# A change to a kernel

A Trainium2 kernel in Tile. Each change is traced through the code before it is run; then its result is given, and at the end why.

## The inputs

From the reference program:

~~~python
D_MODEL = 1024
BATCH = 1
SEQ = 512
DEPTH = 2
CONV_CH = 512
N_HEADS = 8
HEAD_DIM = 64
ATTN_CH = N_HEADS * HEAD_DIM
D_MIX = CONV_CH + ATTN_CH
D_IN = 2 * CONV_CH + 3 * ATTN_CH
CONV_K = 31
GRID_W = 64
WIN_R = 8
WIN_C = 16
Q_CB = 16
N_CB = GRID_W // Q_CB
BAND_C = Q_CB + WIN_C
D_FF = 2816
N_EXPERTS = 8
TOP_K = 2
D_FF_EXPERT = 3584
MOE_BLK = 128
N_DENSE = (DEPTH + 1) // 2
N_MOE = DEPTH // 2
D_PLE = 256
LN_EPS = 1e-5
DEEPNORM_ALPHA = (2.0 * DEPTH) ** 0.25
DEEPNORM_BETA = (8.0 * DEPTH) ** -0.25
kernel_name = "hybrid_conformer_natten_moe_deepnorm_encoder"
_drawn_inputs = setup_inputs
def setup_inputs(seed: int = 0) -> dict:
    key = jax.random.key(seed)
    ks = jax.random.split(key, 32)
    f32 = jnp.float32
    nrm = lambda k, shape, s: jax.random.normal(k, shape, f32) * s
    gain = lambda k, shape: 1.0 + 0.02 * jax.random.normal(k, shape, f32)
    return {
        "x": jax.random.normal(ks[0], (BATCH, SEQ, D_MODEL), f32),
        "p": jax.random.normal(ks[1], (DEPTH, BATCH, SEQ, D_PLE), f32),
        "ln_in_g": gain(ks[2], (D_MODEL,)),
        "ln_in_b": nrm(ks[3], (D_MODEL,), 0.02),
        "w_in": nrm(ks[4], (DEPTH, D_MODEL, D_IN), D_MODEL ** -0.5),
        "b_in": nrm(ks[5], (DEPTH, D_IN), 0.02),
        "conv_w": nrm(ks[6], (DEPTH, CONV_K, CONV_CH), CONV_K ** -0.5),
        "conv_b": nrm(ks[7], (DEPTH, CONV_CH), 0.02),
        "conv_ln_g": gain(ks[8], (DEPTH, CONV_CH)),
        "conv_ln_b": nrm(ks[9], (DEPTH, CONV_CH), 0.02),
        "rpb": nrm(ks[10], (DEPTH, N_HEADS, 2 * WIN_R - 1, 2 * WIN_C - 1), 0.02),
        "w_out": nrm(ks[11], (DEPTH, D_MIX, D_MODEL), D_MIX ** -0.5 * DEEPNORM_BETA),
        "b_out": nrm(ks[12], (DEPTH, D_MODEL), 0.02),
        "ln1_g": gain(ks[13], (DEPTH, D_MODEL)),
        "ln1_b": nrm(ks[14], (DEPTH, D_MODEL), 0.02),
        "ffn_w1": nrm(ks[15], (N_DENSE, D_MODEL, D_FF), D_MODEL ** -0.5),
        "ffn_w3": nrm(ks[16], (N_DENSE, D_MODEL, D_FF), D_MODEL ** -0.5),
        "ffn_w2": nrm(ks[17], (N_DENSE, D_FF, D_MODEL), D_FF ** -0.5 * DEEPNORM_BETA),
        "w_router": nrm(ks[18], (N_MOE, D_MODEL, N_EXPERTS), D_MODEL ** -0.5),
        "moe_w1": nrm(ks[19], (N_MOE, N_EXPERTS, D_MODEL, D_FF_EXPERT), D_MODEL ** -0.5),
        "moe_w3": nrm(ks[20], (N_MOE, N_EXPERTS, D_MODEL, D_FF_EXPERT), D_MODEL ** -0.5),
        "moe_w2": nrm(ks[21], (N_MOE, N_EXPERTS, D_FF_EXPERT, D_MODEL), D_FF_EXPERT ** -0.5 * DEEPNORM_BETA),
        "ple_w": nrm(ks[22], (DEPTH, D_PLE, D_MODEL), D_PLE ** -0.5 * DEEPNORM_BETA),
        "ple_gate_w": nrm(ks[23], (DEPTH, D_MODEL, D_MODEL), D_MODEL ** -0.5),
        "ple_gate_b": nrm(ks[24], (DEPTH, D_MODEL), 0.02),
        "ln2_g": gain(ks[25], (DEPTH, D_MODEL)),
        "ln2_b": nrm(ks[26], (DEPTH, D_MODEL), 0.02),
    }
def setup_inputs(seed=0):
    import zlib
    import numpy as np
    out = dict(_drawn_inputs(seed))
    spreads = {}
    factors = {'b_in': 6.306,
     'conv_b': 4.451,
     'conv_ln_g': 4.884,
     'conv_ln_b': 6.48,
     'rpb': 52.245,
     'ple_gate_b': 24.908,
     'b_out': 3.021}
    for name, (base, spread) in spreads.items():
        noise = np.random.default_rng([zlib.crc32(name.encode()), seed]).standard_normal(out[name].shape)
        drawn = base * np.exp(spread * noise) if base else spread * noise
        out[name] = __import__('jax').numpy.asarray(drawn.astype(out[name].dtype))
    for name, factor in factors.items():
        out[name] = (out[name] * factor).astype(out[name].dtype)
    return out
~~~

## The kernel

This version passes the check below. Parts that the changes do not touch are left out, as marked.

~~~python
from contextlib import ExitStack
import numpy as np
import concourse.bass as bass
import concourse.tile as tile
from concourse import mybir
from concourse._compat import with_exitstack
from concourse.masks import make_identity
F32 = mybir.dt.float32
F32R = mybir.dt.float32r
F16 = mybir.dt.float16
I32 = mybir.dt.int32
U32 = mybir.dt.uint32
AF = mybir.ActivationFunctionType
OP = mybir.AluOpType
AX = mybir.AxisListType
PSUM = bass.MemoryType.PSUM
DRAM = bass.MemoryType.DRAM
P = 128
T = 512
TB = T // P
D = 1024
KD = D // P
DEPTH = 2
CH = 512
CB = CH // P
NH = 8
# ... lines 27 to 31 left out
NCB = GW // QC
# ... lines 33 to 36 left out
NE = 8
FE = 3584
EPS = 1e-5
ALPHA = (2.0 * DEPTH) ** 0.25
NEG = -1.0e30
C_BIN, C_CW, C_CB, C_CG, C_CLB, C_L1G, C_L1B, C_L2G, C_L2B, C_N = 0, 20, 144, 148, 152, 156, 164, 172, 180, 188
# ... lines 43 to 45 left out
def encoder_kernel(ctx: ExitStack, tc: tile.TileContext, A: dict, out: bass.AP, dbg=None):
# ... lines 47 to 49 left out
    const = ctx.enter_context(tc.tile_pool(name="const", bufs=1))
    small = ctx.enter_context(tc.tile_pool(name="small", bufs=4))
    res = ctx.enter_context(tc.tile_pool(name="res", bufs=1))
# ... lines 53 to 55 left out
    def mm_tile(shape=None):
        return psum.tile(shape or [P, 512], F32, tag="mm", name="mm", bufs=6)
    def tp_tile(shape=None):
        return psum.tile(shape or [P, 4, P], F32, tag="tp", name="tp", bufs=2)
    R = [res.tile([P, D], F32, name=f"R{t}") for t in range(TB)]
    for tb in range(TB):
        nc.sync.dma_start(R[tb], A["x"][0, tb * P:(tb + 1) * P, :])
    cols = const.tile([P, DEPTH * C_N + 16], F32, name="cols")
# ... lines 64 to 70 left out
    def col(i, base, k=0):
        c = i * C_N + base + k
        return cols[:, c:c + 1]
    def bcast_row(dst, row):
        n = row.shape[-1]
        nc.sync.dma_start(dst, bass.AP(tensor=row.tensor, offset=row.offset, ap=[[0, P], [1, n]]))
    def split(hi, lo, src, eng=None):
        nc.scalar.activation(hi, src, AF.Copy)
        (eng or nc.vector).tensor_tensor(lo, src, hi.bitcast(F32), op=OP.subtract)
    def mm3(o, lh, ll, rh, rl, start, stop):
        nc.tensor.matmul(o, lhsT=lh, rhs=rh, start=start, stop=False)
        nc.tensor.matmul(o, lhsT=lh, rhs=rl, start=False, stop=False)
        nc.tensor.matmul(o, lhsT=ll, rhs=rh, start=False, stop=stop)
    dense = ExitStack()
    whl = dense.enter_context(tc.tile_pool(name="whl", bufs=3))
    tpool = dense.enter_context(tc.tile_pool(name="tpool", bufs=4))
    def unit():
        return tpool.tile([P, 2, 4, T], F32R, tag="T", name="T")
    def kslice(w, r0, nk, c0, n):
        return w[r0:r0 + nk * P, c0:c0 + n].rearrange("(k p) c -> p k c", p=P)
    class Stream:
        def __init__(self):
            self.specs, self.ready = [], []
        def add(self, a, b, *pieces):
            self.specs.append((a, b, pieces))
        def issue(self, eng=None):
            if not self.specs:
                return
            a, b, pieces = self.specs.pop(0)
            raw = wraw.tile([P, 2048], F32, tag="raw", name="raw")[:, :a * b].rearrange("p (a b) -> p a b", b=b)
            n = b // len(pieces)
            for q, src in enumerate(pieces):
                nc.sync.dma_start(raw[:, :, q * n:(q + 1) * n], src)
            hi = whl.tile([P, 2048], F32R, tag="hi", name="hi")[:, :a * b].rearrange("p (a b) -> p a b", b=b)
            lo = whl.tile([P, 2048], F32R, tag="lo", name="lo")[:, :a * b].rearrange("p (a b) -> p a b", b=b)
            split(hi, lo, raw, eng)
            self.ready.append((hi, lo))
        def next(self):
            return self.ready.pop(0)
    st = Stream()
    FG = ((0, 8), (8, 8), (16, 6))
    for i in range(DEPTH):
        w = A["w_in"][i]
        for h in range(2):
            st.add(4, 512, kslice(w, h * 512, 4, 2048, 512))
        for c in range(4):
            st.add(KD, 256, kslice(w, 0, KD, c * P, P), kslice(w, 0, KD, CH + c * P, P))
            st.add(KD, 256, kslice(w, 0, KD, 1024 + c * P, P), kslice(w, 0, KD, 1536 + c * P, P))
        for ch in range(2):
            for r0 in (512, 0):
                st.add(4, 512, kslice(A["w_out"][i], r0, 4, ch * 512, 512))
        for ch in range(2):
            for h in range(2):
                st.add(4, 512, kslice(A["ple_gate_w"][i], h * 512, 4, ch * 512, 512))
        if i % 2 == 0:
            for f0, nf in FG:
                for f in range(f0, f0 + nf):
                    st.add(KD, 256, kslice(A["ffn_w1"][0], 0, KD, f * P, P), kslice(A["ffn_w3"][0], 0, KD, f * P, P))
                for ch in range(2):
# ... lines 130 to 140 stand in the diff
                nc.vector.bn_stats(s6[:, h], x[:, h * 512:(h + 1) * 512])
            mv = small.tile([P, 2], F32, name="mv")
            nc.vector.bn_aggr(mv, s6)
            ve = small.tile([P, 1], F32, name="ve")
            nc.vector.tensor_scalar(ve, mv[:, 1:2], EPS, None, op0=OP.add)
            rs = small.tile([P, 1], F32, name="rs")
# ... lines 147 to 190 stand in the diff
        for k in range(nk):
            mm3(ps, uh[:, k0 + k, ts], ul[:, k0 + k, ts], w[0][:, k], w[1][:, k], start and k == 0, stop and k == nk - 1)
# ... lines 193 to 199 stand in the diff
            for tb in range(TB):
                if h == 0 and tb == TB - 1 and middle is not None:
                    middle()
                tok_block(pss[tb], tb, hT[h], 0, 4, w, h == 0, h == 1)
# ... lines 204 to 210 stand in the diff
            ap = es.enter_context(tc.tile_pool(name=f"attn{i}", bufs=1))
            vd = dram.tile([T, CH], F32, name=f"vd{i}")
            vb = ap.tile([P, CH], F32, name="vb", tag="u", bufs=3)
            bcast_row(vb, A["b_in"][i, 2048:2560])
            for tb in range(TB):
                vt = ap.tile([P, CH], F32, name="vt", tag="w2k", bufs=4)
                nc.vector.tensor_tensor(vt, vps[tb], vb, op=OP.add)
                nc.sync.dma_start(vd[tb * P:(tb + 1) * P, :], vt)
# ... lines 219 to 224 stand in the diff
            ma_h, ma_l = mixa[:, 0], mixa[:, 1]
            def load_v(hp):
                v = ap.tile([P, NCB, 2, P], F32, name="v", bufs=2)
                for j in range(NCB):
                    for ih in range(2):
                        src = vd[:, :].rearrange("(r c) n -> r c n", c=GW)[ih * 4:ih * 4 + 4, BAND0[j]:BAND0[j] + BAND, hp * P:(hp + 1) * P]
                        nc.sync.dma_start(v[:, j, ih], src)
                vb_hp[hp] = v
            class Tile:
                pass
            def load_bias(t):
                t.E = ap.tile([P, 2, 256], F32, name="E", bufs=2)
                nc.sync.dma_start(t.E, A["bias"][i, t.hp, t.j])
            def stage_a(t):
                q, k = qk[t.hp]
                kv = k.rearrange("p (r c) -> p r c", c=GW)
                ss = mm_tile([P, 2, 256])
                t.S = ap.tile([P, 2, 256], F32, name="S", bufs=3)
                mx = small.tile([P, 2], F32, name="mx")
                sm = small.tile([P, 2], F32, name="sm")
                for s in range(2):
# ... lines 246 to 251 stand in the diff
                nc.vector.tensor_scalar(nm, mx, -1.0, None, op0=OP.mult)
                for s in range(2):
                    nc.scalar.activation(t.S[:, s], t.S[:, s], AF.Exp, bias=nm[:, s:s + 1], accum_out=sm[:, s:s + 1])
                t.sm = sm
            def stage_b(t):
                pt = tp_tile()
                for s in range(2):
                    for ih in range(2):
                        nc.tensor.transpose(pt[:, 2 * s + ih], t.S[:, s, ih * P:(ih + 1) * P], ident)
                t.pT = ap.tile([P, 4, P], F32, name="pT", bufs=2)
                nc.scalar.activation(t.pT, pt, AF.Copy)
                t.rc = small.tile([P, 2], F32, name="rc")
                nc.vector.reciprocal(t.rc, t.sm)
            def stage_c(t):
                po = mm_tile([P, 2, 64])
                for s in range(2):
                    for ih in range(2):
                        nc.tensor.matmul(po[:, s], lhsT=t.pT[:, 2 * s + ih], rhs=vb_hp[t.hp][:, t.j, ih, s * 64:(s + 1) * 64],
                                         start=ih == 0, stop=ih == 1)
                t.o = ap.tile([P, 2, 64], F32, name="o", bufs=2)
                nc.vector.tensor_tensor(t.o, po, t.rc[:, :, None].to_broadcast([P, 2, 64]), op=OP.mult)
            def stage_d(t):
                pt = tp_tile([P, P])
                nc.tensor.transpose(pt, t.o.rearrange("p a b -> p (a b)"), ident)
                pv = pt.rearrange("p (r c) -> p r c", c=QC)
                mh = ma_h[:, t.hp].rearrange("p (r c) -> p r c", c=GW)[:, :, t.j * QC:(t.j + 1) * QC]
                ml = ma_l[:, t.hp].rearrange("p (r c) -> p r c", c=GW)[:, :, t.j * QC:(t.j + 1) * QC]
                nc.scalar.activation(mh, pv, AF.Copy)
                nc.vector.tensor_tensor(ml, pv, mh.bitcast(F32), op=OP.subtract)
            def slot(main=None, light=False):
                for t in list(pipe):
                    t.age += 1
                    if t.age == 2:
                        stage_b(t)
                    elif t.age == 3:
                        stage_c(t)
# ... lines 288 to 294 stand in the diff
                    if taps_p:
                        taps_p.pop(0)()
                if main is not None:
                    main()
                if ready:
                    t = ready.pop(0)
                    stage_a(t)
                    pipe.append(t)
                    t.age = 0
                    if ready:
                        load_bias(ready[0])
            def hblock(w, c0, evac):
                o = mm_tile()
                def half(h):
                    def f():
                        th, tl = hT[h][:, 0], hT[h][:, 1]
                        for q in range(4):
                            k = 4 * h + q
                            mm3(o, w[0][:, k, c0:c0 + P], w[1][:, k, c0:c0 + P], th[:, q], tl[:, q], k == 0, k == KD - 1)
# ... lines 314 to 316 left out
                for h in range(2):
                    slot(half(h), light=c0 == 0)
            def glu(cb):
                w = st.next()
                st.issue(nc.gpsimd)
                at = ap.tile([P, T], F32, name="at", tag="w2k", bufs=4)
                tg = ap.tile([P, T], F32, name="tg", tag="w2k", bufs=4)
                u = ap.tile([P, T + 30], F32, name="u", tag="u", bufs=3)
                nc.gpsimd.memset(u[:, :15], 0.0)
                nc.gpsimd.memset(u[:, T + 15:], 0.0)
                hblock(w, 0, lambda o: nc.scalar.activation(at, o, AF.Identity, scale=0.5, bias=hbias[:, cb:cb + 1]))
                hblock(w, P, lambda o: nc.scalar.activation(tg, o, AF.Tanh, scale=0.5, bias=hbias[:, 4 + cb:5 + cb]))
                nc.vector.scalar_tensor_tensor(out=u[:, 15:T + 15], in0=tg, scalar=1.0, in1=at, op0=OP.add, op1=OP.mult)
                y = acc[cb]
                cw = lambda t: col(i, C_CW, cb * KW + t)
# ... lines 332 to 344 stand in the diff
                w = st.next()
                st.issue(nc.gpsimd if hp < 3 else None)
                load_v(hp)
                q = ap.tile([P, T], F32, name="q", bufs=1)
                k = ap.tile([P, T], F32, name="k", bufs=1)
                hblock(w, 0, lambda o: nc.vector.tensor_scalar(
                    q.rearrange("p (j r c) -> p r j c", r=ROWS, c=QC), o.rearrange("p (r j c) -> p r j c", r=ROWS, c=QC),
                    col(i, C_BIN, 8 + hp), 0.125, op0=OP.add, op1=OP.mult))
                hblock(w, P, lambda o: nc.scalar.activation(k, o, AF.Identity, bias=col(i, C_BIN, 12 + hp)))
                qk[hp] = (q, k)
                for j in range(NCB):
# ... lines 356 to 359 left out
                    ready.append(t)
# ... lines 361 to 363 left out
            wo = [st.next()]
            pso = [[None] * TB, [None] * TB]
            def part(ch, tbs, hps):
                def f():
                    for tb in tbs:
                        if pso[ch][tb] is None:
                            pso[ch][tb] = mm_tile()
                        ts = slice(tb * P, (tb + 1) * P)
                        for hp in hps:
                            mm3(pso[ch][tb], ma_h[:, hp, ts], ma_l[:, hp, ts], wo[ch][0][:, hp], wo[ch][1][:, hp], hp == 0, False)
                return f
            for hp in range(3):
                slot(part(0, (0, 1), (hp,)))
            while ready or pipe:
# ... lines 378 to 383 stand in the diff
            for cb in range(CB):
                nc.tensor.matmul(pm, lhsT=onesm, rhs=acc[cb], start=cb == 0, stop=cb == CB - 1)
            pvr = tp_tile([P, 4])
            sqs = []
            for cb in range(CB):
                nc.vector.tensor_tensor(acc[cb], acc[cb], pm, op=OP.subtract)
                sq = ap.tile([P, T], F32, name="sq", tag="w2k", bufs=4)
                nc.scalar.activation(sq, acc[cb], AF.Square)
                sqs.append(sq)
            part(0, (0, 1), (3,))()
            part(0, (2, 3), (0,))()
            for tb in range(TB):
                for cb in range(CB):
                    nc.tensor.matmul(pvr[:, tb:tb + 1], lhsT=sqs[cb][:, tb * P:(tb + 1) * P], rhs=onesm[:, :1],
                                     start=cb == 0, stop=cb == CB - 1)
            ve = small.tile([P, 4], F32, name="ve4")
            nc.vector.tensor_scalar(ve, pvr, EPS, None, op0=OP.add)
            rs = small.tile([P, 4], F32, name="rs4")
            nc.gpsimd.tensor_tensor(rs, ve, neghalf, op=OP.pow)
            part(0, (2,), (1, 2, 3))()
            pr = tp_tile([P, T])
            for tb in range(TB):
                nc.tensor.matmul(pr[:, tb * P:(tb + 1) * P], lhsT=rs[:, tb:tb + 1].to_broadcast([P, P]), rhs=ident,
                                 start=True, stop=True)
            st.issue()
            wc = st.next()
            part(0, (3,), (1, 2, 3))()
            for cb in range(CB):
                nc.vector.tensor_tensor(acc[cb], acc[cb], pr, op=OP.mult)
                nc.scalar.activation(acc[cb], acc[cb], AF.Silu, scale=col(i, C_CG, cb), bias=col(i, C_CLB, cb))
                nc.scalar.activation(mh[:, cb], acc[cb], AF.Copy)
                nc.vector.tensor_tensor(ml[:, cb], acc[cb], mh[:, cb].bitcast(F32), op=OP.subtract)
            wo.append(st.next())
            st.issue()
            part(1, (0, 1), range(4))()
            for tb in range(TB):
                tok_block(pso[0][tb], tb, mixc, 0, 4, wc, False, True)
                add_res(0, tb, pso[0][tb])
            wc = st.next()
# ... lines 423 to 428 left out
    def add_res(ch, tb, ps):
        x = R[tb][:, ch * 512:(ch + 1) * 512]
        nc.vector.tensor_tensor(x, x, ps, op=OP.add)
    class Ple:
        def __init__(self, work, i, hT):
            self.work, self.i, self.hT = work, i, hT
            pr = work.tile([P, TB, DPLE], F32, name="pr", tag="w4k", bufs=2)
            nc.sync.dma_start(pr, A["p"][i, 0].rearrange("(t p) c -> p t c", p=P))
            self.u = work.tile([P, 2, 4, T], F32R, name="U", tag="U", bufs=1)
            self.pT, self.wp = self.u[:, :, 0:2], self.u[:, :, 2:4]
            for k in range(2):
                pt = tp_tile()
                for tb in range(TB):
                    nc.tensor.transpose(pt[:, tb], pr[:, tb, k * P:(k + 1) * P], ident)
                v = pt.rearrange("p a b -> p (a b)")
                nc.scalar.activation(self.pT[:, 0, k], v, AF.Copy)
                nc.vector.tensor_tensor(self.pT[:, 1, k], v, self.pT[:, 0, k].bitcast(F32), op=OP.subtract)
            self.gb = work.tile([P, D], F32, name="gb", tag="bo", bufs=1)
            bcast_row(self.gb, A["ple_gate_b"][i])
        def half(self, ch):
# ... lines 449 to 467 stand in the diff
            gs = [unit() for _ in range((nf + 3) // 4)]
            for f in range(f0, f0 + nf):
                w = st.next()
                ps = []
                for s in range(2):
                    o = mm_tile()
                    for k in range(KD):
                        th, tl = hT[k // 4][:, 0], hT[k // 4][:, 1]
                        mm3(o, w[0][:, k, s * P:(s + 1) * P], w[1][:, k, s * P:(s + 1) * P], th[:, k % 4], tl[:, k % 4], k == 0, k == KD - 1)
                    ps.append(o)
                    if s == 0:
                        st.issue()
                gu = gs[(f - f0) // 4]
                gh, gl = gu[:, 0, (f - f0) % 4], gu[:, 1, (f - f0) % 4]
                s1 = work.tile([P, T], F32, name="s1", tag="w2k", bufs=3)
                nc.scalar.activation(s1, ps[0], AF.Silu)
                nc.vector.tensor_tensor(s1, s1, ps[1], op=OP.mult)
                nc.scalar.activation(gh, s1, AF.Copy)
                nc.vector.tensor_tensor(gl, s1, gh.bitcast(F32), op=OP.subtract)
            for ch in range(2):
                if f0 == 16 and ch == 1:
                    break
                pss = [mm_tile() for _ in range(TB)]
                nchunk = (nf + 3) // 4
                for c in range(nchunk):
                    w = st.next()
                    for tb in range(TB):
                        tok_block(pss[tb], tb, gs[c], 0, min(4, nf - 4 * c), w, c == 0, c == nchunk - 1)
                        if tb == 0:
                            st.issue()
                for tb in range(TB):
                    add_res(ch, tb, pss[tb])
        w = pair_chunks()
        def block(tb):
            ps = mm_tile()
# ... lines 503 to 509 stand in the diff
            nc.sync.dma_start(out[tb * P:(tb + 1) * P, :], R[tb])
# ... lines 511 to 521 stand in the diff
    arm = const.tile([P, NE], I32, name="arm")
    first = const.tile([P, NE], I32, name="first")
# ... lines 524 to 530 stand in the diff
            lg = mm_tile([P, NE])
            ts = slice(tb * P, (tb + 1) * P)
            for k in range(KD):
                for s in range(2):
                    nc.tensor.matmul(lg, lhsT=hT[k // 4][:, s, k % 4, ts].bitcast(F32), rhs=wr[:, k], start=k == 0 and s == 0,
                                     stop=k == KD - 1 and s == 1)
            ls = rt.tile([P, NE], F32, name="ls", bufs=2)
            nc.vector.tensor_copy(ls, lg)
            v8 = rt.tile([P, 8], F32, name="v8", bufs=2)
            nc.vector.max(v8, ls)
            i8 = rt.tile([P, 8], U32, name="i8", bufs=2)
# ... lines 542 to 551 stand in the diff
            es = rt.tile([P, 1], F32, name="es", bufs=2)
            nc.scalar.activation(ed, ed, AF.Exp, accum_out=es)
            er = rt.tile([P, 1], F32, name="er", bufs=2)
            nc.vector.reciprocal(er, es)
            nc.vector.tensor_scalar(gate[:, tb], ed, er, None, op0=OP.mult)
            sels.append(sel)
            ohs.append(oh)
        for tb in range(TB):
            pp = mm_tile([P, NE])
            for b in range(tb + 1):
                nc.tensor.matmul(pp, lhsT=before if b == tb else ones, rhs=sels[b], start=b == 0, stop=b == tb)
            pos = rt.tile([P, NE], F32, name="pos", bufs=4)
            nc.vector.tensor_scalar(pos, pp, 1.0, None, op0=OP.add)
            nc.vector.tensor_tensor(slot[:, tb], pos, sels[tb], op=OP.mult)
            nc.vector.tensor_scalar(slot[:, tb], slot[:, tb], -1.0, None, op0=OP.add)
            poss.append(pos)
        pc = mm_tile([P, NE])
        for b in range(TB):
            nc.tensor.matmul(pc, lhsT=ones, rhs=sels[b], start=b == 0, stop=b == TB - 1)
        cnt = rt.tile([P, NE], F32, name="cnt")
        nc.vector.tensor_copy(cnt, pc)
        af = rt.tile([P, NE], F32, name="af")
        nc.vector.tensor_scalar(af, cnt, float(NV[0]), None, op0=OP.is_gt)
        for n in NV[1:-1]:
            nc.vector.scalar_tensor_tensor(out=af, in0=cnt, scalar=float(n), in1=af, op0=OP.is_gt, op1=OP.add)
        nc.vector.tensor_copy(arm, af)
        start = rt.tile([P, NE], F32, name="start")
        nc.vector.memset(start[:, 0:1], 0.0)
        for e in range(1, NE):
            nc.vector.tensor_tensor(start[:, e:e + 1], start[:, e - 1:e], cnt[:, e - 1:e], op=OP.add)
        nc.vector.tensor_copy(first, start)
        for tb in range(TB):
            rowi = rt.tile([P, NE], F32, name="rowi", bufs=2)
            nc.vector.scalar_tensor_tensor(out=rowi, in0=poss[tb], scalar=-1.0, in1=start, op0=OP.add, op1=OP.add)
            df = rt.tile([P, 2], F32, name="df", bufs=2)
            for s in range(2):
                d8 = rt.tile([P, NE], F32, name="d8", bufs=2)
                nc.vector.tensor_tensor(d8, rowi, ohs[tb][:, s], op=OP.mult)
                nc.vector.tensor_reduce(df[:, s:s + 1], d8, axis=AX.X, op=OP.add)
            nc.vector.tensor_copy(dest[:, tb], df)
    def moe(mo):
        WS, XS = 1024.0, 16.0
        h16 = mo.tile([P, 2, TB, D], F16, name="h16")
        for q in range(2):
            raw = wraw.tile([P, 2048], F32, tag="raw", name="raw").rearrange("p (a b) -> p a b", b=D)
            nc.sync.dma_start(raw, hdram[q * 256:(q + 1) * 256, :].rearrange("(a p) d -> p a d", p=P))
            hi, lo = h16[:, 0, 2 * q:2 * q + 2], h16[:, 1, 2 * q:2 * q + 2]
# ... lines 599 to 601 left out
        nc.gpsimd.iota(iota, pattern=[[1, T]], base=0, channel_multiplier=0, allow_small_or_imprecise_dtypes=True)
        def mload(a, src):
            raw = wraw.tile([P, 2048], F32, tag="raw", name="raw")[:, :a * 256].rearrange("p (a b) -> p a b", b=256)
            nc.sync.dma_start(raw, src)
            hi = mo.tile([P, 2048], F16, tag="whi", name="whi", bufs=4)[:, :a * 256].rearrange("p (a b) -> p a b", b=256)
            lo = mo.tile([P, 2048], F16, tag="wlo", name="wlo", bufs=4)[:, :a * 256].rearrange("p (a b) -> p a b", b=256)
# ... lines 608 to 610 left out
        def expert(e, n, row):
            w1, w3, w2 = A["moe_w1"][0, e], A["moe_w3"][0, e], A["moe_w2"][0, e]
            nf = FE // P
            S = mo.tile([P, TB, T], F16, name="S", tag="S")
# ... lines 615 to 631 left out
            def mmf(o, hi, lo, x, k, c, start, stop):
                cs = slice(c * P, (c + 1) * P)
# ... lines 634 to 636 left out
            for c in range(nf // 2):
                wa = mload(KD, kslice(w1, 0, KD, c * 256, 256))
                wb = mload(KD, kslice(w3, 0, KD, c * 256, 256))
                for f in range(2):
                    ps = []
                    for w in (wa, wb):
                        o = mm_tile([P, n])
                        for k in range(KD):
                            mmf(o, w[0], w[1], (X[:, 0, k], X[:, 1, k]), k, f, k == 0, k == KD - 1)
                        ps.append(o)
                    sil = mo.tile([P, T], F32, name="sil", tag="sil", bufs=2)[:, :n]
                    nc.scalar.activation(sil, ps[0], AF.Silu, scale=1.0 / (WS * XS))
                    gf = mo.tile([P, T], F32, name="gf", tag="gf", bufs=2)[:, :n]
                    nc.vector.scalar_tensor_tensor(out=gf, in0=ps[1], scalar=1.0 / WS, in1=sil, op0=OP.mult, op1=OP.mult)
                    gh, gl = G[:, 0, 2 * c + f], G[:, 1, 2 * c + f]
                    nc.scalar.activation(gh, gf, AF.Copy)
                    nc.gpsimd.tensor_tensor(gl, gf, gh, op=OP.subtract)
            for d in range(4):
                ps = [mm_tile([P, n]) for _ in range(2)]
                for q in range(4):
                    hi, lo = mload(7, kslice(w2, q * 7 * P, 7, d * 256, 256))
                    for c in range(2):
                        for k in range(7):
                            f = 7 * q + k
                            mmf(ps[c], hi, lo, (G[:, 0, f], G[:, 1, f]), k, c, f == 0, f == nf - 1)
                yT = []
                for c in range(2):
                    y = mo.tile([P, T], F32, name="yT", tag="yT", bufs=4)[:, :n]
                    nc.scalar.activation(y, ps[c], AF.Copy, scale=1.0 / (WS * XS))
                    yT.append(y)
                for b in range(0, n, P):
                    m = min(P, n - b)
                    pt = tp_tile([P, 256])
                    for c in range(2):
                        nc.tensor.transpose(pt[:m, c * P:(c + 1) * P], yT[c][:, b:b + m], ident)
                    Y = mo.tile([P, 256], F32, name="Y", tag="Y", bufs=4)
                    nc.vector.tensor_copy(Y[:m], pt[:m])
                    nc.gpsimd.dma_start(ydram[bass.ds(row + b, m), d * 256:(d + 1) * 256], Y[:m])
        for e in range(NE):
            v = nc.values_load(arm[0:1, e:e + 1], min_val=0, max_val=len(NV) - 1)
            row = nc.values_load(first[0:1, e:e + 1], engines=[mybir.EngineType.Pool], min_val=0, max_val=2 * T)
            for a, _ in enumerate(tc.Switch(v, len(NV))):
                if NV[a]:
                    expert(e, NV[a], row)
    def finish(work):
        gr = work.tile([P, D], F32, name="gr")
        br = work.tile([P, D], F32, name="br")
        bcast_row(gr, A["ln2_g"][1])
        bcast_row(br, A["ln2_b"][1])
        for tb in range(TB):
            x = R[tb]
            for s in range(2):
                y = work.tile([P, D], F32, name="y", bufs=4)
# ... lines 690 to 696 stand in the diff
            nc.vector.bn_aggr(mv, st)
            ve = small.tile([P, 1], F32, name="ve")
            nc.vector.tensor_scalar(ve, mv[:, 1:2], EPS, None, op0=OP.add)
            rs = small.tile([P, 1], F32, name="rs")
            nc.gpsimd.tensor_tensor(rs, ve, neghalf[:, :1], op=OP.pow)
            xn = work.tile([P, D], F32, name="xn", bufs=2)
            nc.vector.tensor_scalar(xn, x, mv[:, 0:1], rs, op0=OP.subtract, op1=OP.mult)
            nc.vector.tensor_tensor(xn, xn, gr, op=OP.mult)
            nc.vector.tensor_tensor(xn, xn, br, op=OP.add)
            nc.sync.dma_start(out[tb * P:(tb + 1) * P, :], xn)
# ... lines 707 to 762 stand in the diff
    dense.close()
    if stop:
        if stop == "e_1":
            dump()
        return
    with tc.tile_pool(name="moe", bufs=1) as mo:
        moe(mo)
    with tc.tile_pool(name="fin", bufs=1) as work:
        finish(work)
def _cols(x, n):
    return np.ascontiguousarray(x.reshape(n, P).T)
def _host(inputs):
    f = {k: np.asarray(v) for k, v in inputs.items()}
    parts = []
    for i in range(DEPTH):
        parts += [_cols(f["b_in"][i], 20),
                  f["conv_w"][i].reshape(KW, CB, P).transpose(2, 1, 0).reshape(P, CB * KW),
                  _cols(f["conv_b"][i], 4), _cols(f["conv_ln_g"][i], 4), _cols(f["conv_ln_b"][i], 4),
                  _cols(f["ln1_g"][i], 8), _cols(f["ln1_b"][i], 8), _cols(f["ln2_g"][i], 8), _cols(f["ln2_b"][i], 8)]
    parts += [_cols(f["ln_in_g"], 8), _cols(f["ln_in_b"], 8)]
    a = {"cols": np.ascontiguousarray(np.concatenate(parts, axis=1))}
    rpb = f["rpb"]
    pad = np.full((DEPTH, NH, 15, 1), NEG, rpb.dtype)
# ... lines 786 to 790 left out
    bias = np.empty((DEPTH, NH // 2, NCB, P, 2, 256), rpb.dtype)
    for j in range(NCB):
# ... lines 793 to 801 left out
        bias[:, :, j] = g.transpose(0, 1, 3, 2, 4)
    a["bias"] = bias
    a["router"] = np.ascontiguousarray(f["w_router"][0].reshape(KD, P, NE).transpose(1, 0, 2).reshape(P, KD * NE))
# ... lines 805 to 822 left out
~~~

## The check

Each version is built for the chip and then run in the instruction-level simulator with its race detector on. The run must end, and the outputs must be finite and agree with the reference within bounds. A version can fail by a data race, a semaphore race, a deadlock, NaN or inf, wrong values, a read of memory that it has not written, or a refusal by the build. The simulator fills memory that was never written with NaN and refuses most reads of bytes that still belong to an earlier tile. Tile gives a tile its slot at its first write; tiles of one tag take their slots in the order in which the code first writes them, while other ready work may be reordered; a deadlock over slots is found when the kernel is built. The race detector takes semaphore waits and drains, with what follows from them, as order. Queue order serves between TensorE's matmuls and transposes, except in the row-tile case below; on another engine it does not order a compute instruction's write after an earlier compute instruction's read, whatever the distance. It also counts as data races, when nothing orders them, two engines on one PSUM bank and 32-partition quadrant, reads included; two matmuls from different row tiles of one tiling mode into one bank and quadrant; and two Pool instructions in which different Q7 cores both read or both write the same 16 partitions, the cores being counted from each operand's start partition. A wait on an engine's compute instruction covers its earlier compute instructions. Most reads of SBUF or PSUM bytes last written under another tensor's name are refused, padding included.

## Change 1, to the kernel above

~~~diff
--- before.py
+++ after.py
@@ -130,11 +130,9 @@
                     for c in range(0, nf, 4):
                         st.add(min(4, nf - c), 512, kslice(A["ffn_w2"][0], (f0 + c) * P, min(4, nf - c), ch * 512, 512))
     class LayerNorm:
-        def __init__(self, work, gcol, bcol, hT, rowg, rowb, after=None):
-            self.a = (work, gcol, bcol, hT, rowg, rowb, after)
-            self.xn = {}
-        def stats(self, tb):
-            work, rowg, rowb, after = self.a[0], self.a[4], self.a[5], self.a[6]
+        def __init__(self, work, gcol, bcol, hT, bufs=2):
+            self.work, self.gcol, self.bcol, self.hT, self.xn, self.bufs = work, gcol, bcol, hT, {}, bufs
+        def norm(self, tb):
             x = R[tb]
             s6 = small.tile([P, 2, 6], F32, name="s6")
             for h in range(2):
@@ -147,44 +145,38 @@
             nc.gpsimd.tensor_tensor(rs, ve, neghalf[:, :1], op=OP.pow)
             nm = small.tile([P, 1], F32, name="nmr")
             nc.vector.scalar_tensor_tensor(out=nm, in0=mv[:, 0:1], scalar=-1.0, in1=rs, op0=OP.mult, op1=OP.mult)
-            xn = work.tile([P, D], F32, name="xn", tag="w4k", bufs=2)
+            xn = self.work.tile([P, D], F32, name="xn", tag="w4k", bufs=self.bufs)
             nc.scalar.activation(xn, x, AF.Identity, scale=rs, bias=nm)
-            nc.gpsimd.tensor_tensor(x, xn, rowg, op=OP.mult)
-            nc.gpsimd.tensor_tensor(x, x, rowb, op=OP.add)
-            if after is not None:
-                after(tb)
             self.xn[tb] = xn
+        def rows(self, g, b, extra=None):
+            self.rg = self.work.tile([P, D], F32, name="rg", tag="rg", bufs=1)
+            self.rb = self.work.tile([P, D], F32, name="rb", tag="rb", bufs=1)
+            bcast_row(self.rg, g)
+            bcast_row(self.rb, b)
+            if extra is not None:
+                bo = self.work.tile([P, D], F32, name="bo", tag="bo", bufs=1)
+                bcast_row(bo, extra)
+                nc.gpsimd.tensor_scalar(self.rg, self.rg, ALPHA, 0.0, op0=OP.mult, op1=OP.add)
+                nc.gpsimd.tensor_scalar(self.rb, self.rb, ALPHA, 0.0, op0=OP.mult, op1=OP.add)
+                nc.gpsimd.tensor_tensor(self.rb, self.rb, bo, op=OP.add)
+        def update(self, tb):
+            nc.gpsimd.tensor_tensor(R[tb], self.xn[tb], self.rg, op=OP.mult)
+            nc.gpsimd.tensor_tensor(R[tb], R[tb], self.rb, op=OP.add)
         def turn(self, tb):
-            work, gcol, bcol, hT = self.a[:4]
-            xn = self.xn.pop(tb)
+            xn = self.xn[tb]
             for h in range(2):
                 pt = tp_tile()
                 for q in range(4):
                     k = 4 * h + q
                     nc.tensor.transpose(pt[:, q], xn[:, k * P:(k + 1) * P], ident)
-                full = work.tile([P, 4, P], F32, name="full", tag="w2k", bufs=3)
+                full = self.work.tile([P, 4, P], F32, name="full", tag="w2k", bufs=3)
                 for q in range(4):
                     k = 4 * h + q
-                    nc.scalar.activation(full[:, q], pt[:, q], AF.Identity, scale=gcol(k), bias=bcol(k))
-                hi = hT[h][:, 0, :, tb * P:(tb + 1) * P]
-                lo = hT[h][:, 1, :, tb * P:(tb + 1) * P]
+                    nc.scalar.activation(full[:, q], pt[:, q], AF.Identity, scale=self.gcol(k), bias=self.bcol(k))
+                hi = self.hT[h][:, 0, :, tb * P:(tb + 1) * P]
+                lo = self.hT[h][:, 1, :, tb * P:(tb + 1) * P]
                 nc.vector.tensor_copy(hi, full)
                 nc.vector.tensor_tensor(lo, full, hi.bitcast(F32), op=OP.subtract)
-    def residual_rows(work, g, b, extra, alpha=ALPHA):
-        gA = work.tile([P, D], F32, name="gA", tag="gA", bufs=1)
-        bA = work.tile([P, D], F32, name="bA", tag="bA", bufs=1)
-        bcast_row(gA, g)
-        bcast_row(bA, b)
-        if alpha == 1.0:
-            return gA, bA
-        nc.scalar.activation(gA, gA, AF.Copy, scale=ALPHA)
-        if extra is not None:
-            bo = work.tile([P, D], F32, name="bo", tag="bo", bufs=1)
-            bcast_row(bo, extra)
-            nc.vector.scalar_tensor_tensor(out=bA, in0=bA, scalar=ALPHA, in1=bo, op0=OP.mult, op1=OP.add)
-        else:
-            nc.scalar.activation(bA, bA, AF.Copy, scale=ALPHA)
-        return gA, bA
     def tok_block(ps, tb, un, k0, nk, w, start, stop):
         uh, ul = un[:, 0], un[:, 1]
         ts = slice(tb * P, (tb + 1) * P)
@@ -193,7 +185,7 @@
     def pair_chunks():
         a, b = st.next(), st.next()
         return a, b
-    def half_blocks(hT, done, middle=None):
+    def half_blocks(hT, done, middle=None, eng=None):
         pss = [mm_tile() for _ in range(TB)]
         for h in range(2):
             w = st.next()
@@ -204,7 +196,7 @@
                 if h:
                     done(tb, pss[tb])
                 if tb == 0:
-                    st.issue()
+                    st.issue(eng if h == 0 else None)
         return pss
     def proj_phase(i, hT, vps):
         with ExitStack() as es:
@@ -219,6 +211,8 @@
             hbias = ap.tile([P, 8], F32, name="hbias")
             nc.vector.tensor_scalar(hbias, cols[:, i * C_N:i * C_N + 8], 0.5, None, op0=OP.mult)
             acc = [ap.tile([P, T], F32, name=f"acc{c}") for c in range(CB)]
+            acc2 = ap.tile([P, T], F32, name="part3")
+            nc.gpsimd.memset(acc2, 0.0)
             taps_v, taps_p = [], []
             qk, vb_hp, ready, pipe = {}, {}, [], []
             mixa = unit()
@@ -246,6 +240,7 @@
                     hs = slice(s * 64, (s + 1) * 64)
                     nc.tensor.matmul(ss[:, s], lhsT=q[hs, t.j * P:(t.j + 1) * P],
                                      rhs=kv[hs, :, BAND0[t.j]:BAND0[t.j] + BAND], start=True, stop=True)
+                for s in range(2):
                     nc.vector.tensor_tensor_reduce(out=t.S[:, s], in0=ss[:, s], in1=t.E[:, s], scale=1.0, scalar=-3.0e38,
                                                    op0=OP.add, op1=OP.max, accum_out=mx[:, s:s + 1])
                 nm = small.tile([P, 2], F32, name="nm")
@@ -288,7 +283,7 @@
                     elif t.age == 4:
                         stage_d(t)
                         pipe.remove(t)
-                for _ in range((2 if light else 3) + (2 if pipe else 0)):
+                for _ in range(4 if pipe else 1 if light else 3):
                     if taps_v:
                         taps_v.pop(0)()
                 for _ in range(2):
@@ -332,13 +327,15 @@
                 nc.vector.tensor_scalar(y, u[:, :T], cw(0), col(i, C_CB, cb), op0=OP.mult, op1=OP.add)
                 def tap_v(t):
                     nc.vector.scalar_tensor_tensor(out=y, in0=u[:, t:t + T], scalar=cw(t), in1=y, op0=OP.mult, op1=OP.add)
-                def tap_p(t):
+                def tap_p(t, y):
                     tm = ap.tile([P, T], F32, name="tm", tag="w2k", bufs=4)
                     nc.scalar.activation(tm, u[:, t:t + T], AF.Copy, scale=cw(t))
                     nc.gpsimd.tensor_tensor(y, y, tm, op=OP.add)
                 for t in range(1, KW):
                     if cb == 1:
-                        taps_p.append(lambda t=t: tap_p(t))
+                        taps_p.append(lambda t=t: tap_p(t, y))
+                    elif cb == 3 and t > 17:
+                        taps_p.append(lambda t=t: tap_p(t, acc2))
                     else:
                         taps_v.append(lambda t=t: tap_v(t))
             def qkproj(hp):
@@ -378,6 +375,7 @@
                 slot()
             while taps_v or taps_p:
                 slot()
+            nc.vector.tensor_tensor(acc[3], acc[3], acc2, op=OP.add)
             mixc = unit()
             mh, ml = mixc[:, 0], mixc[:, 1]
             pm = mm_tile()
@@ -449,19 +447,23 @@
             raw = wraw.tile([P, 2048], F32, tag="raw", name="raw")[:, :1024].rearrange("p (a b) -> p a b", b=512)
             nc.sync.dma_start(raw, kslice(A["ple_w"][self.i], 0, 2, ch * 512, 512))
             split(self.wp[:, 0], self.wp[:, 1], raw)
+        def emb(self, tb):
+            ts = slice(tb * P, (tb + 1) * P)
+            pp = mm_tile()
+            for k in range(2):
+                mm3(pp, self.pT[:, 0, k, ts], self.pT[:, 1, k, ts], self.wp[:, 0, k], self.wp[:, 1, k], k == 0, k == 1)
+            self.pp[tb] = pp
         def done(self, ch):
             cs = slice(ch * 512, (ch + 1) * 512)
-            pT, wp = self.pT, self.wp
+            self.pp = {}
             def f(tb, ps):
-                ts = slice(tb * P, (tb + 1) * P)
-                pp = mm_tile()
-                for k in range(2):
-                    mm3(pp, pT[:, 0, k, ts], pT[:, 1, k, ts], wp[:, 0, k], wp[:, 1, k], k == 0, k == 1)
+                if tb not in self.pp:
+                    self.emb(tb)
                 z = self.work.tile([P, 512], F32, name="z", tag="w2k", bufs=3)
                 nc.vector.tensor_tensor(z, ps, self.gb[:, cs], op=OP.add)
-                nc.scalar.activation(z, z, AF.Tanh, scale=0.5)
-                nc.vector.scalar_tensor_tensor(out=z, in0=z, scalar=1.0, in1=pp, op0=OP.add, op1=OP.mult)
-                nc.vector.scalar_tensor_tensor(out=R[tb][:, cs], in0=z, scalar=0.5, in1=R[tb][:, cs], op0=OP.mult, op1=OP.add)
+                nc.scalar.activation(z, z, AF.Sigmoid)
+                nc.vector.tensor_tensor(z, z, self.pp[tb], op=OP.mult)
+                nc.vector.scalar_tensor_tensor(out=R[tb][:, cs], in0=R[tb][:, cs], scalar=ALPHA, in1=z, op0=OP.mult, op1=OP.add)
             return f
     def ffn(work, hT, ln, vnext):
         for g, (f0, nf) in enumerate(FG):
@@ -503,7 +505,6 @@
             tok_block(ps, tb, gs[0], 0, 4, w[0], True, False)
             tok_block(ps, tb, gs[1], 0, 2, w[1], False, True)
             add_res(1, tb, ps)
-            ln.stats(tb)
         return block
     def dump():
         for tb in range(TB):
@@ -511,11 +512,6 @@
     NV = dbg.get("NV", (0, 128, 192, 256, 384, 512))
     iota8 = const.tile([P, NE], F32, name="iota8")
     nc.gpsimd.iota(iota8, pattern=[[1, NE]], base=0, channel_multiplier=0, allow_small_or_imprecise_dtypes=True)
-    before = const.tile([P, P], F32, name="before")
-    nc.gpsimd.memset(before, 1.0)
-    nc.gpsimd.affine_select(out=before, in_=before, pattern=[[1, P]], compare_op=OP.is_gt, fill=0.0, base=0, channel_multiplier=-1)
-    ones = const.tile([P, P], F32, name="ones")
-    nc.vector.memset(ones, 1.0)
     slot = const.tile([P, TB, NE], F32, name="slot")
     gate = const.tile([P, TB, 2], F32, name="gate")
     dest = const.tile([P, TB, 2], I32, name="dest")
@@ -524,7 +520,12 @@
     hdram = dram.tile([T, D], F32, name="hdram")
     ydram = dram.tile([3 * T, D], F32, name="ydram")
     def route(rt, hT):
-        wr = const.tile([P, KD, NE], F32, name="wr")
+        before = rt.tile([P, P], F32, name="before")
+        nc.gpsimd.memset(before, 1.0)
+        nc.gpsimd.affine_select(out=before, in_=before, pattern=[[1, P]], compare_op=OP.is_gt, fill=0.0, base=0, channel_multiplier=-1)
+        ones = rt.tile([P, P], F32, name="ones")
+        nc.gpsimd.memset(ones, 1.0)
+        wr = rt.tile([P, KD, NE], F32, name="wr")
         nc.scalar.dma_start(wr.rearrange("p k e -> p (k e)"), A["router"])
         sels, ohs, poss = [], [], []
         for tb in range(TB):
@@ -542,10 +543,10 @@
             nc.vector.max_index(i8, v8, ls)
             f8 = rt.tile([P, 8], F32, name="f8", bufs=2)
             nc.vector.tensor_copy(f8, i8)
-            oh = const.tile([P, 2, NE], F32, name=f"oh{tb}")
+            oh = rt.tile([P, 2, NE], F32, name=f"oh{tb}")
             for s in range(2):
                 nc.vector.tensor_scalar(oh[:, s], iota8, f8[:, s:s + 1], None, op0=OP.is_equal)
-            sel = const.tile([P, NE], F32, name=f"sel{tb}")
+            sel = rt.tile([P, NE], F32, name=f"sel{tb}")
             nc.vector.tensor_tensor(sel, oh[:, 0], oh[:, 1], op=OP.add)
             ed = rt.tile([P, 2], F32, name="ed", bufs=2)
             nc.vector.tensor_scalar(ed, v8[:, 0:2], v8[:, 0:1], None, op0=OP.subtract)
@@ -690,7 +691,7 @@
                 nc.gpsimd.indirect_dma_start(out=y, out_offset=None, in_=ydram[0:2 * T, :],
                                              in_offset=bass.IndirectOffsetOnAxis(ap=dest[:, tb, s:s + 1], axis=0))
                 nc.vector.scalar_tensor_tensor(out=x, in0=y, scalar=gate[:, tb, s:s + 1], in1=x, op0=OP.mult, op1=OP.add)
-            st = small.tile([P, 2, 6], F32, name="st")
+            st = small.tile([P, 2, 6], F32, name="s6")
             for h in range(2):
                 nc.vector.bn_stats(st[:, h], x[:, h * 512:(h + 1) * 512])
             mv = small.tile([P, 2], F32, name="mv")
@@ -707,56 +708,74 @@
     dense.enter_context(tc.manual_schedule())
     hT = [unit(), unit()]
     with tc.tile_pool(name="ln0", bufs=1) as work:
-        gA, bA = residual_rows(work, A["ln_in_g"], A["ln_in_b"], A["b_out"][0])
         base = DEPTH * C_N
-        ln = LayerNorm(work, lambda k: cols[:, base + k:base + k + 1], lambda k: cols[:, base + 8 + k:base + 9 + k], hT, gA, bA)
+        ln = LayerNorm(work, lambda k: cols[:, base + k:base + k + 1], lambda k: cols[:, base + 8 + k:base + 9 + k], hT, bufs=4)
         for tb in range(TB):
-            ln.stats(tb)
+            ln.norm(tb)
             if tb:
                 ln.turn(tb - 1)
-            if 0 < tb < 3:
+            if tb == 2:
                 st.issue()
-        vps = half_blocks(hT, lambda tb, ps: None, lambda: ln.turn(TB - 1))
+        ln.rows(A["ln_in_g"], A["ln_in_b"], A["b_out"][0])
+        for tb in range(TB - 1):
+            ln.update(tb)
+        st.issue()
+        def middle():
+            ln.turn(TB - 1)
+            ln.update(TB - 1)
+        vps = half_blocks(hT, lambda tb, ps: None, middle)
     for i in range(DEPTH):
         moe_layer = i % 2 == 1
         last_block = proj_phase(i, hT, vps)
         with tc.tile_pool(name=f"mid{i}", bufs=1) as work:
-            gA, bA = residual_rows(work, A["ln1_g"][i], A["ln1_b"][i], None, 1.0 if moe_layer else ALPHA)
             hT = [unit(), unit()]
-            def spill(tb):
-                nc.sync.dma_start(hdram[tb * P:(tb + 1) * P, :], R[tb])
-                nc.scalar.activation(R[tb], R[tb], AF.Copy, scale=ALPHA)
-            ln = LayerNorm(work, lambda k: col(i, C_L1G, k), lambda k: col(i, C_L1B, k), hT, gA, bA, spill if moe_layer else None)
+            ln = LayerNorm(work, lambda k: col(i, C_L1G, k), lambda k: col(i, C_L1B, k), hT)
             ple = Ple(work, i, hT)
+            def after(tb):
+                ln.update(tb)
+                if moe_layer:
+                    nc.sync.dma_start(hdram[tb * P:(tb + 1) * P, :], R[tb])
             for tb in range(TB):
                 last_block(tb)
-                ln.stats(tb)
-                if tb:
+                ln.norm(tb)
+                if tb == 0:
+                    ln.rows(A["ln1_g"][i], A["ln1_b"][i])
+                else:
                     ln.turn(tb - 1)
+                    after(tb - 1)
                 if tb == 1:
                     st.issue()
             ple.half(0)
+            done = ple.done(0)
             def middle():
+                ple.emb(0)
+                ple.emb(1)
                 ln.turn(TB - 1)
+                after(TB - 1)
                 if moe_layer:
                     route(work, hT)
-            half_blocks(hT, ple.done(0), middle)
+            half_blocks(hT, done, middle)
             ple.half(1)
             half_blocks(hT, ple.done(1))
             st.issue()
             if i == 0:
-                gA, bA = residual_rows(work, A["ln2_g"][i], A["ln2_b"][i], A["b_out"][i + 1])
-                ln = LayerNorm(work, lambda k: col(0, C_L2G, k), lambda k: col(0, C_L2B, k), None, gA, bA)
+                ln = LayerNorm(work, lambda k: col(0, C_L2G, k), lambda k: col(0, C_L2B, k), None)
+                ln.rows(A["ln2_g"][i], A["ln2_b"][i], A["b_out"][i + 1])
                 block = ffn(work, hT, ln, None)
-                hT = [unit(), unit()]
-                ln.a = ln.a[:3] + (hT,) + ln.a[4:]
+                ln.hT = hT = [unit(), unit()]
                 for tb in range(TB):
                     block(tb)
-                    if tb:
+                    ln.norm(tb)
+                    if tb == 0:
+                        st.issue()
+                    else:
                         ln.turn(tb - 1)
-                    if tb == 0 or tb == TB - 1:
-                        st.issue()
-                vps = half_blocks(hT, lambda tb, ps: None, lambda: ln.turn(TB - 1))
+                        ln.update(tb - 1)
+                st.issue(nc.gpsimd)
+                def middle():
+                    ln.turn(TB - 1)
+                    ln.update(TB - 1)
+                vps = half_blocks(hT, lambda tb, ps: None, middle)
                 if stop == "ln2_0":
                     dump()
                     break
~~~

### Trace

1. Diff in order.
 - `LayerNorm`: `stats` becomes `norm`, `rows` and `update`; row tiles take tags `rg`, `rb`, `bo` (bufs=1); `xn` (tag `w4k`) gets `bufs=self.bufs`; `residual_rows` goes.
 - `half_blocks`: new `eng` for the first-half `st.issue`.
 - `proj_phase`: new 2 KiB tile `acc2` ("part3").
 - `stage_a`: a second `for s in range(2):` puts both score matmuls before both `tensor_tensor_reduce`.
 - `slot`: tap rate changes; taps 18 to 30 of cb 3 go to `acc2` on Pool; `acc2` is added to `acc[3]` later.
 - `Ple`: `emb` split out, `Sigmoid` replaces tanh, ALPHA now applied in `done`.
 - `ffn`: `ln.stats` dropped from `block`. Routing constants move from `const` to `rt`; small tile `st` renamed `s6`.
 - Driver: new order of norm, turn, update, issue; `emb(0)`, `emb(1)` in the mid `middle`.

2. `xn` lifetimes. In the mid loop, trip 1 runs `norm(1)`, `turn(0)`, `after(0)`; trip 2 writes `xn[2]` after `update(0)` has been emitted. Two slots therefore hold `xn[tb]` and `xn[tb-1]`. `pr` shares `w4k`, but its transposes are emitted in `Ple.__init__`, before any `norm`. In ln0 all four `xn` live until `update`, and `bufs=4` covers that. The slot count closes.

3. Residual algebra. Is ALPHA applied exactly once? The first rows call has `extra`, giving ALPHA·LN + b_out[0], as before. The ln1 rows have no extra, so R holds plain LN, and `hdram` receives that for the MoE layer. `done` then writes `scalar=ALPHA` times R plus z, once per channel half. The old 0.5·(tanh(z/2)+1)·pp equals sigmoid(z)·pp. `update(3)` sits in `middle`, which runs at h == 0, while `done` runs at h == 1, so R[3] is updated first. The ln2 rows use `extra` b_out[1]. Values agree.

4. PSUM slots in the mid `middle`. Can `mm` (6 slots) run out? At h=0, tb=3, `pss[0..2]` have been written and `pss[3]` has not, so it owns no slot. `emb(0)` and `emb(1)` make five. Each `lg` in `route` takes the sixth and is released by `nc.vector.tensor_copy(ls, lg)`; route's `pp` and `pc` are released by their reads likewise. Then `pss[3]` takes the sixth. At h=1, `done(0)` and `done(1)` free pss and pp pairs before `emb(2)`. `ple.done(0)` resets `self.pp` before `middle` fills it, and `done(1)` makes a fresh dictionary. No cycle is shown here.

5. Stream. ln0 issued twice before (tb 1 and 2); now it issues at tb == 2 and once after the loop: still two. The ffn tail issued at tb 0 and 3; now at tb 0 and after the loop. With three `hi`/`lo` slots, the pair `w` plus one fits, and the last issue follows `block(3)`, whose matmuls are the last readers of the pair. Counts agree.

6. Convolution taps. `acc2` is zeroed by `nc.gpsimd.memset(acc2, 0.0)` before any tap adds to it. cb 3 has taps 1..17 on Vector and 18..30 on Pool, all 30. `while taps_v or taps_p` drains both lists before `acc[3]` takes `acc2`. Can the slower rate hold `u` (tag `u`, 3 slots) too long? If glu and qkproj alternate, as the stream specs are ordered, u0's 30 taps start in qkproj(0): 1+1+3+3 = 8, then glu(1) gives 1+4+4+4 = 13, and qkproj(1) supplies the other 9. `u3`, which needs u0's slot, comes later in glu(3). The calling loop is left out, but the count leaves room on that order.

7. Space. `proj_phase` grows by 2048 bytes. The constants leaving `const` are `before` 512, `ones` 512, `wr` 256, four `oh` of 64 and four `sel` of 32: 1664. The `st` tag in `small` saves 4·64 = 256. Net growth is 128 bytes. The total cannot be formed, since the `wraw` pool line and some constants are left out.

8. Operands of new Pool instructions. `rows` uses `tensor_scalar` and `tensor_tensor` on SBUF only, and each starts at partition 0, so each Q7 core stays on its own 16 partitions. `ones` by Pool memset is SBUF also. The rows are written by `bcast_row` before use. Legal by memory.

9. `stage_a`. The printed body is now:
 `nc.tensor.matmul(ss[:, s], lhsT=q[hs, ...], rhs=kv[hs, ...], start=True, stop=True)` for s = 0, 1, then the reduces. `hs = slice(s * 64, (s + 1) * 64)`, so s=0 contracts partitions 0–63 and s=1 partitions 64–127. The tile position's row follows where lhsT and rhs start in SBUF: row 0 and row 64. These are two row tiles of one tiling mode (K=64, M=128). `ss = mm_tile([P, 2, 256])` is 2·256·4 = 2048 bytes, exactly one bank; both outputs cover all 128 partitions, hence all four quadrants, in columns 0–255 and 256–511.
 Question: does anything order matmul 1 after matmul 0? Formerly, emitted order was matmul 0, Vector reduce reading `ss[:, 0]`, matmul 1. Tile serializes Vector and TensorE on one bank, so matmul 1 waited for the reduce, which had waited for matmul 0: a semaphore chain. That chain went with the split loop. Now the pair are neighbours on TensorE with no read of the bank between them; the next access of `ss` by another engine is the first reduce, after both.

10. Is queue order enough for that pair? The Trainium skill's PSUM page says different row tiles may not access the same bank at one time and that software must synchronise them; it measured two such writes in one bank and quadrant as a collision, with wrong sums for narrow outputs. Disjoint columns do not help, since a bank is a separate RAM per partition. Its TensorE page has matmuls on differing row groups running concurrently about 4 ns apart. Tile gives two TensorE instructions queue order only, and the check excepts row tiles from queue order. `start=True` on both also clears the bank's bits, but each matmul is its own group and nothing accumulates later, so that adds no second fault. The pair stays unordered, at the first `stage_a` and at each later one.

11. Other adjacent TensorE pairs. `stage_b` transposes and `stage_c` matmuls contract all 128 partitions, so they are one row tile. `emb` and `mm3` likewise. Only `stage_a` contracts 64 partitions.

12. Weighing. Values, slots and counts close in steps 2 to 6. Space is tight but grows only 128 bytes, with the total unseen. Step 9 is present on every schedule: two matmuls from row tiles 0 and 64 into one bank and all its quadrants, with the intervening Vector read that used to order them removed. The forecast is a data race reported in the first attention tile.

Verdict before the run: it fails with a data race (chance of passing: 4 in 100).

### Result

The version failed with a data race.

~~~text
PsumBankConflict: PSUM bank conflict (core 0): PE WRITE(mm_604) and the earlier PE WRITE(mm_604) both use PSUM bank 5, partitions 0-31, and nothing orders them: the earlier instruction is PE instruction #237 and engine PE is only synchronized with PE instructions through #224. PSUM collision: two Tensor Engine matmuls from different row tiles (stationary operands at SBUF partitions 0 and 64, tiling mode 64x128) write the same PSUM bank quadrant (partitions 0-127 and 0-127) without ordering. The PE array runs different row tiles of one tiling mode concurrently; on trn2 this is NRT error 1004 (PSUM_COLLISION) at 4 or more fp32 columns per matmul and silently wrong sums at 1-2 columns.
Prior Instruction I-608 :  PE Matmult wait:S[Activation_49]>=45 out=[dt.float32@mm_604_set:[[512, 128], [1, 256]]] in=[dt.float32@k_515_set:[[512, 64], [64, 8], [1, 32]], dt.float32@q_514_set:[[512, 64], [1, 128]]] start_tensor_calc=True stop_tensor_calc=True tile_size=(64, 128) tile_position=(0, 0) 
Current Instruction I-609 :  PE Matmult out=[dt.float32@mm_604_set+256:[[512, 128], [1, 256]]] in=[dt.float32@k_515_set+32768:[[512, 64], [64, 8], [1, 32]], dt.float32@q_514_set+32768:[[512, 64], [1, 128]]] start_tensor_calc=True stop_tensor_calc=True tile_size=(64, 128) tile_position=(64, 0)  update:S[PE_49]+=14
~~~

## Trying a fix

Step 9 found this fault: instructions I-608 and I-609 are its s=0 and s=1 score matmuls, at `tile_position` (0, 0) and (64, 0), both writing `mm_604` in bank 5, the second at column offset 256. A repair must give each row tile its own bank, which keeps the new order of matmuls before reduces.

~~~diff
--- before.py
+++ after.py
@@ -233,5 +233,5 @@
                 q, k = qk[t.hp]
                 kv = k.rearrange("p (r c) -> p r c", c=GW)
-                ss = mm_tile([P, 2, 256])
+                ss = [mm_tile([P, 256]) for _ in range(2)]
                 t.S = ap.tile([P, 2, 256], F32, name="S", bufs=3)
                 mx = small.tile([P, 2], F32, name="mx")
@@ -239,8 +239,8 @@
                 for s in range(2):
                     hs = slice(s * 64, (s + 1) * 64)
-                    nc.tensor.matmul(ss[:, s], lhsT=q[hs, t.j * P:(t.j + 1) * P],
+                    nc.tensor.matmul(ss[s], lhsT=q[hs, t.j * P:(t.j + 1) * P],
                                      rhs=kv[hs, :, BAND0[t.j]:BAND0[t.j] + BAND], start=True, stop=True)
                 for s in range(2):
-                    nc.vector.tensor_tensor_reduce(out=t.S[:, s], in0=ss[:, s], in1=t.E[:, s], scale=1.0, scalar=-3.0e38,
+                    nc.vector.tensor_tensor_reduce(out=t.S[:, s], in0=ss[s], in1=t.E[:, s], scale=1.0, scalar=-3.0e38,
                                                    op0=OP.add, op1=OP.max, accum_out=mx[:, s:s + 1])
                 nm = small.tile([P, 2], F32, name="nm")
~~~

Two live `mm` tiles occupy different banks, so the row tiles no longer meet; a slot's next writer waits for its reader. The pair costs one more `mm` slot. In `slot` the count is at most two `pso` tiles or one `o`, one `po` and two `ss`: five of six. Space does not grow. The remaining risk is a later fault or a value difference that the first stop hid. Chance of passing: 83 in 100.

The patched version passed the check.

The run bears out that the pair needs no order once each matmul writes its own bank, and that the rest of the change passes; the patched version was not run on a chip. The patch cures the fault and keeps matmuls before reduces. It gives up one more `mm` slot per call of `stage_a`. The try's "must give each row tile its own bank" is too strong: the old single loop ordered the pair through its reduce. The printed code shows no other place to mend.

## Why change 1 failed

The deciding rule is that TensorE queue order does not cover two row tiles of one tiling mode that write one PSUM bank and quadrant. It stands in the stated check and in the Trainium skill's PSUM page. What protected these lines before was the reduce of `ss[:, 0]` between the matmuls. A chip would be exposed to the same fault: that page measured error 1004 at four or more fp32 columns, and each matmul here writes 256 (this kernel was not run on a chip).

The trace in hindsight. Step 9 decided it, by following the removed reduce and the operands' start partitions; step 10 supplied the rule. The message confirms both.

Step 7's "Net growth is 128 bytes", repeated in step 12 as "grows only 128 bytes", is false as a figure for the whole change. It fits `proj_phase` alone: 2048 − 1664 − 256. During ln0, `bufs=4` adds two `xn` tiles, 8192 bytes, so growth there is 8192 − 1664 − 256 = 6272. The patched version keeps these allocations and builds, so space is settled.

Step 11's "Only `stage_a`" rests partly on left-out lines, and step 6 on an assumed calling order. The passing run shows no second fault behind the first.

To carry over. When a reordering removes another engine's access of a PSUM bank from between two matmuls, check whether their operands start at different SBUF row tiles and whether both write one PSUM bank and quadrant. If so, that access may have been their only ordering, and separate banks are one cure.
